# A change to a kernel

A Trainium2 kernel in raw Bass. Each change is traced through the code before it is run; then its result is given, and at the end why.

## The inputs

From the reference program:

~~~python
D_MODEL = 1024
BATCH = 1
SEQ = 256
DEPTH = 1
HEAD_DIM = 64
NSA_HEADS = D_MODEL // 128
NSA_KV_HEADS = 2
NSA_GROUP = NSA_HEADS // NSA_KV_HEADS
CMP_LEN = 32
CMP_STRIDE = 16
CMP_HIDDEN = 4 * HEAD_DIM
SLC_BLOCK = 64
SLC_TOPN = 16
WINDOW = 512
Q_BLOCK = 128
NSA_BRANCHES = 3
POOL_WINDOWS = (2, 4, 8, 16)
POOL_WIDTH = D_MODEL // 4
POOL_GROUP_DIM = POOL_WIDTH // 4
CONV_WIDTH = D_MODEL // 4
CONV_K = 3
N_BRANCHES = 3
NSA_Q_DIM = NSA_HEADS * HEAD_DIM
NSA_KV_DIM = 6 * NSA_KV_HEADS * HEAD_DIM
NSA_GATE_DIM = NSA_HEADS * NSA_BRANCHES
MERGE_GATE_DIM = N_BRANCHES * D_MODEL
IN_SIZES = (NSA_Q_DIM, NSA_KV_DIM, NSA_GATE_DIM, POOL_WIDTH, CONV_WIDTH, CONV_WIDTH, CONV_WIDTH, MERGE_GATE_DIM)
IN_DIM = NSA_Q_DIM + NSA_KV_DIM + NSA_GATE_DIM + POOL_WIDTH + 3 * CONV_WIDTH + MERGE_GATE_DIM
N_EXPERT_GROUPS = 4
EXPERTS_PER_GROUP = 8
N_EXPERTS = N_EXPERT_GROUPS * EXPERTS_PER_GROUP
EXPERT_TOP_K = 2
D_EXPERT = D_MODEL // 4
RMS_EPS = 1e-6
NEG_INF = -1e30
def setup_inputs(seed: int = 0) -> dict:
    key = jax.random.key(seed)
    ks = jax.random.split(key, 24)
    nrm = lambda k, shape, s: jax.random.normal(k, shape, jnp.float32) * s
    L, D = DEPTH, D_MODEL
    return {
        'x': nrm(ks[0], (BATCH, SEQ, D), 1.0),
        'norm1_g': 1.0 + nrm(ks[1], (L, D), 0.02),
        'w_in': nrm(ks[2], (L, D, IN_DIM), D ** -0.5),
        'cmp_pe': nrm(ks[3], (L, 2, CMP_LEN, HEAD_DIM), 0.1),
        'cmp_w1': nrm(ks[4], (L, 2, CMP_LEN * HEAD_DIM, CMP_HIDDEN), (CMP_LEN * HEAD_DIM) ** -0.5),
        'cmp_w2': nrm(ks[5], (L, 2, CMP_HIDDEN, HEAD_DIM), CMP_HIDDEN ** -0.5),
        'w_nsa_proj': nrm(ks[6], (L, NSA_Q_DIM, D), NSA_Q_DIM ** -0.5),
        'pool_w': nrm(ks[7], (L, len(POOL_WINDOWS), POOL_GROUP_DIM, POOL_GROUP_DIM), POOL_GROUP_DIM ** -0.5),
        'pool_scale': 1.0 + nrm(ks[8], (L, POOL_WIDTH), 0.02),
        'w_pool_proj': nrm(ks[9], (L, POOL_WIDTH, D), POOL_WIDTH ** -0.5),
        'conv_w': nrm(ks[10], (L, CONV_K, CONV_WIDTH), CONV_K ** -0.5),
        'w_conv_proj': nrm(ks[11], (L, CONV_WIDTH, D), CONV_WIDTH ** -0.5),
        'w_o': nrm(ks[12], (L, D, D), D ** -0.5),
        'norm2_g': 1.0 + nrm(ks[13], (L, D), 0.02),
        'router_group_w': nrm(ks[14], (L, D, N_EXPERT_GROUPS), D ** -0.5),
        'router_group_b': nrm(ks[15], (L, N_EXPERT_GROUPS), 0.01),
        'router_expert_w': nrm(ks[16], (L, D, N_EXPERTS), D ** -0.5),
        'router_expert_b': nrm(ks[17], (L, N_EXPERTS), 0.01),
        'expert_w1': nrm(ks[18], (L, N_EXPERTS, D, D_EXPERT), D ** -0.5),
        'expert_w3': nrm(ks[19], (L, N_EXPERTS, D, D_EXPERT), D ** -0.5),
        'expert_w2': nrm(ks[20], (L, N_EXPERTS, D_EXPERT, D), D_EXPERT ** -0.5),
        'final_norm_g': 1.0 + nrm(ks[21], (D,), 0.02),
    }
def setup_inputs(seed=0):
    import zlib
    import numpy as np
    out = dict(_drawn_inputs(seed))
    spreads = {}
    factors = {'pool_scale': 4.603,
     'router_group_b': 48.552,
     'router_expert_b': 28.335,
     'final_norm_g': 7.575,
     'cmp_pe': 5.253,
     'norm2_g': 3.387}
    for name, (base, spread) in spreads.items():
        noise = np.random.default_rng([zlib.crc32(name.encode()), seed]).standard_normal(out[name].shape)
        drawn = base * np.exp(spread * noise) if base else spread * noise
        out[name] = __import__('jax').numpy.asarray(drawn.astype(out[name].dtype))
    for name, factor in factors.items():
        out[name] = (out[name] * factor).astype(out[name].dtype)
    return out
~~~

## The kernel

This version passes the check below. Parts that the changes do not touch are left out, as marked.

~~~python
from contextlib import ExitStack
import concourse.bass as bass
from concourse import mybir
ALU = mybir.AluOpType
ACT = mybir.ActivationFunctionType
AX = mybir.AxisListType
F32 = mybir.dt.float32
F32R = mybir.dt.float32r
I32 = mybir.dt.int32
P = 128
D = 1024
T = 256
NT = T // P
KT = D // P
HD = 64
HEADS = 8
KVG = 2
REP = HEADS // KVG
# ... lines 19 to 23 left out
GROUPS, PER_GROUP = 4, 8
NE = GROUPS * PER_GROUP
ROWS = 1 + GROUPS
RC = ROWS * PER_GROUP
HID = D // 4
HT = HID // P
QC = D // 4
NQT = D // QC
PIECES = ((0, 256), (256, 512), (512, 768), (768, 896), (896, 1024))
NP = len(PIECES)
CAP = 32
EB = P // CAP
NB = NE // EB
EPS = 1e-6
NEG = -1e30
SLOT = 2048
SLOTS = 24
# ... lines 41 to 49 left out
HALF = D // 2
# ... lines 51 to 66 left out
MAXPASS = T // CAP
# ... lines 68 to 87 left out
K_CB = K_FOLD2 + RC
# ... lines 89 to 94 left out
def build(nc, x, params, consts, front, projs, small, wgrp, vecs, routerw, routerb, experts, out):
    with ExitStack() as ctx:
# ... lines 97 to 100 left out
        def over(name, shape, base, at=0):
            return nc.alloc_sbuf_tensor_at(name, shape, F32, offset=start[base] + 4 * at)
        def sem(name):
            return ctx.enter_context(nc.semaphore(name))
        bank = [ctx.enter_context(nc.psum_tensor(f"bank{i}", [P, 512], F32)) for i in range(8)]
        h = sb("h", [P, NT, D])
        con = sb("con", [P, K_DIST])
        prm = sb("prm", [P, PR_N])
        ring = sb("ring", [P, SLOTS, SLOT])
        stat = sb("stat", [P, 64])
        part = {s: over(f"part{s}", [P, SLOT], "ring", s * SLOT) for s in range(SET_A, SET_B + 4)}
        xs = over("xs", [P, NT, D], "ring", SLOT_PROJHI * SLOT)
        xhi = over("xhi", [P, KT, T], "ring", SLOT_XHI * SLOT)
        xlo = over("xlo", [P, KT, T], "ring", SLOT_XLO * SLOT)
        merged = over("merged", [P, NT, D], "ring", SLOT_MERGED * SLOT)
        qT = over("qT", [P, REP, T], "ring", SLOT_Q * SLOT)
        conf = over("conf", [P, K_N - K_DIST], "ring", SLOT_Q * SLOT + REP * T)
# ... lines 118 to 122 left out
        vbd = sb("vbd", [P, KVG, REP * HD])
        pcs = sb("pcs", [P, 4, NT * HEADS])
        att = over("att", [P, SLOT], "ring", SLOT_ATT * SLOT)
        sPT1 = sb("sPT1", [P, 3 * P])
        qcur = sb("qcur", [P, T])
        hidg = over("hidg", [P, 4, 2 * NCMP], "qcur")
        hidu = over("hidu", [P, 4, 2 * NCMP], "qcur", 8 * NCMP)
# ... lines 130 to 135 left out
        oT = over("oT", [P, REP, T], "ring", SLOT_O * SLOT)
        gab = sb("gab", [P, 2, 512])
        wg = sb("wg", [P, 2, P])
        mixed = over("mixed", [P, 2, 2, T], "ring", SLOT_MIX * SLOT)
        rw = sb("rw", [P, KT, HD])
        rb = sb("rb", [P, RC])
        kT = kv[:, 0:2 * T].rearrange("p (b t) -> p b t", b=2)
        vN = kv[:, 2 * T:4 * T].rearrange("p (b t c) -> p b t c", b=2, t=NT)
        ga, gb = gab[:, 0], gab[:, 1]
# ... lines 145 to 155 left out
        mixhi = over("mixhi", [P, 1024], "ring", SLOT_MIX * SLOT + 1024)
        mixlo = over("mixlo", [P, 1024], "ring", SLOT_MIX * SLOT)
        projhi = over("projhi", [P, 2, PROJ], "ring", SLOT_PROJHI * SLOT)
        projlo = over("projlo", [P, 2, PROJ], "ring", SLOT_PROJ * SLOT)
        osplit = over("osplit", [P, 2, 4, T], "ring", SLOT_ATT * SLOT)
# ... lines 161 to 169 left out
        pcw = over("pcw", [P, 2, 512], "ring", SLOT_O * SLOT + 1024)
        pc = pcw[:, 0].rearrange("p (a c) -> p a c", c=32)
        pcT = pcw[:, 1].rearrange("p (a q) -> p a q", q=P)
        mhi = over("mhi", [P, KT, T], "ring", SLOT_XHI * SLOT)
        mlo = over("mlo", [P, KT, T], "ring", SLOT_XLO * SLOT)
        routed = over("routed", [P, 3, NT, NE], "wg")
        comb, mask, rank = routed[:, 0], routed[:, 1], routed[:, 2]
# ... lines 177 to 184 stand in the diff
        selw = otmp[:].rearrange("p (t e j) -> p t e j", t=NT, e=EB)
# ... lines 186 to 196 stand in the diff
        rslot = stat[:, 40:41]
        ident = con[:, K_ID:K_ID + P]
        dist = conf[:, 0:3 * P]
        tri = con[:, K_TRI:K_TRI + P]
        ones = con[:, K_ONE:K_ONE + P]
        iota = con[:, K_IOTA:K_IOTA + CAP]
        cbias = con[:, K_CB:K_CB + NT * HEADS * 16].rearrange("p (a c) -> p a c", c=16)
# ... lines 204 to 207 left out
        fold2 = con[:, K_FOLD2:K_FOLD2 + RC]
# ... lines 209 to 227 left out
        ssq_done = sem("ssq_done")
# ... lines 229 to 308 left out
        count_full = sem("count_full")
        sel_done = sem("sel_done")
        cmb_full = sem("cmb_full")
        cmb_done = sem("cmb_done")
        xg_full = sem("xg_full")
        xg0_done = sem("xg0_done")
        xg1_done = sem("xg1_done")
        hid1_full = sem("hid1_full")
# ... lines 317 to 322 stand in the diff
        dve_fin = sem("dve_fin")
        act_fin = sem("act_fin")
        comb_done = sem("comb_done")
        comb_in = sem("comb_in")
        comb_ready = sem("comb_ready")
        hT_full = sem("hT_full")
        hT_done = sem("hT_done")
        hn_done = sem("hn_done")
        rank_done = sem("rank_done")
        sel_step = sem("sel_step")
        def rows(ap):
# ... lines 334 to 344 left out
        def raw(n, half):
            return ring[:, slot(n, half)]
# ... lines 347 to 356 left out
        def floats(n):
            return KT // 2 * VGC if n == CH_VG else SLOT
        def proj(i):
            return ring[:, SLOT_PROJ, (i % 2) * PROJ:(i % 2 + 1) * PROJ]
        def landed(eng, n, half):
            eng.wait_ge(chunk_in[slot(n, half)], 16 * (len(before(n)) + 1))
        def have_high(act, n, half):
            landed(act, n, half)
            c = floats(n)
            nc.scalar.copy(high(n, half)[:, 0:c].bitcast(F32R), raw(n, half)[:, 0:c]).then_inc(hi_done, 1)
        def have_low(dve, n, half):
            c = floats(n)
            dve.wait_ge(hi_done, splits(n, half))
            nc.vector.tensor_tensor(low(n, half)[:, 0:c].bitcast(F32R), raw(n, half)[:, 0:c], high(n, half)[:, 0:c], ALU.subtract).then_inc(split_done, 1)
        def xT(k):
            return bank[(0, 1, 2, 3, 6, 7, 5, 5)[k]][:, (k == 7) * T:((k == 7) + 1) * T]
# ... lines 373 to 379 stand in the diff
        def sum_of_piece(t, p):
            c0, c1 = PIECES[p]
            return summed(t, c0 // QC)[:, c0 % QC:c0 % QC + c1 - c0]
        block = ctx.enter_context(nc.Block())
        @block.sync
        def _(sp):
            for t in range(NT):
                sp.dma_start(h[:, t], x[t * P:(t + 1) * P]).then_inc(x_in[t], 16)
# ... lines 388 to 405 left out
            def slots_of(c):
                return ring[:, AT[c]:AT[c] + 2].rearrange("p s c -> p (s c)")
            def early(first, end):
                for c in range(first, end):
                    sp.dma_start(ring[:, c], single(c)).then_inc(expert_in[c // 2], 16)
# ... lines 411 to 478 left out
            for c in range(SLOTS, SLOTS + SINGLES):
                sp.wait_ge(expert_used, GIVEN + earlier(c) + 1)
                sp.dma_start(ring[:, AT[c]], single(c)).then_inc(expert_in[AT[c] // 2] if c % 2 else single_in, 16)
# ... lines 482 to 485 left out
            for c, f, sem_in in ((NC - 2, slice(0, ECHUNK), expert_in[AT[NC - 2] // 2]), (NC - 1, slice(0, half), last_half_in),
                                 (NC - 1, slice(half, ECHUNK), last_in)):
                sp.wait_ge(expert_used, GIVEN + earlier(c) + 1)
                sp.dma_start(ring[:, AT[c], f], single(c)[:, f]).then_inc(sem_in, 16)
            sp.wait_ge(passes_done, 1)
            passes = sp.value_load(npass[0:1, 0:1], min_val=1, max_val=MAXPASS)
            rounds = experts.rearrange("(r b) q p c -> r b q p c", b=ROUND)
            with sp.Fori(1, passes * (NB // ROUND)) as r:
                for c in range(0, NC - 2, 2):
                    sp.wait_ge(expert_used, r * NC + (GIVEN + earlier(c + 1) + 1))
                    sp.dma_start(slots_of(c), rounds[bass.ds(r % (NB // ROUND), 1), c // NQ, c % NQ // 2]
                                 .rearrange("o p c -> (o p) c")).then_inc(expert_in[AT[c] // 2], 16)
                for c, f, sem_in in ((NC - 2, slice(0, ECHUNK), expert_in[AT[NC - 2] // 2]), (NC - 1, slice(0, half), last_half_in),
                                     (NC - 1, slice(half, ECHUNK), last_in)):
                    sp.wait_ge(expert_used, r * NC + (GIVEN + earlier(c) + 1))
                    o = c % 2 * ECHUNK
                    sp.dma_start(ring[:, AT[c], f], rounds[bass.ds(r % (NB // ROUND), 1), c // NQ, c % NQ // 2, :, o + f.start:o + f.stop]
                                 .rearrange("o p c -> (o p) c")).then_inc(sem_in, 16)
            sp.wait_ge(expert_used, passes * (NC * NB // ROUND) + (GIVEN - NQ + 2))
            sp.dma_start(fing[:], vecs.to_broadcast([P, D])).then_inc(vec_in, 16)
            for half, t in ((0, 0), (0, 1), (1, 0)):
                c = slice(half * HALF, (half + 1) * HALF)
# ... lines 508 to 511 left out
        def _(pool):
# ... lines 513 to 517 left out
            nc.gpsimd.memset(vbd[:], 0.0).then_inc(zeros_set, 1)
            nc.gpsimd.memset(stat[:, 32:34], -0.5).then_inc(zeros_set, 1)
# ... lines 520 to 523 left out
            def step(ins):
                steps[0] += 1
                ins.then_inc(pool_step, 1)
                pool.wait_ge(pool_step, steps[0])
            def rstd(col, done):
                nc.gpsimd.tensor_tensor(stat[:, col + 2:col + 4], stat[:, col:col + 2], stat[:, 32:34], ALU.pow).then_inc(done, 1)
            def half_means(first, col, before, done):
                pool.wait_ge(ssq_done, before + NT)
                step(nc.gpsimd.tensor_scalar(stat[:, col:col + 2], stat[:, first:first + 2], EPS, None, ALU.add))
                pool.wait_ge(ssq_done, before + 2 * NT)
                step(nc.gpsimd.tensor_tensor(stat[:, col:col + 2], stat[:, col:col + 2], stat[:, first + 2:first + 4], ALU.add))
                rstd(col, done)
            for t in range(NT):
                pool.wait_ge(ssq_done, t + 1)
                step(nc.gpsimd.tensor_scalar(stat[:, 20 + t:21 + t], stat[:, t:t + 1], EPS, None, ALU.add))
                nc.gpsimd.tensor_tensor(stat[:, 22 + t:23 + t], stat[:, 20 + t:21 + t], stat[:, 32:33], ALU.pow).then_inc(rstd_done, 1)
            pool.wait_ge(small_in, 64)
            pool.wait_ge(prm_in, 16)
            step(nc.gpsimd.tensor_tensor(rw[:], rw[:], prm[:, PR_G2:PR_G2 + KT].unsqueeze(2).to_broadcast([P, KT, HD]), ALU.mult))
            for n in range(2):
                pool.wait_ge((poolT_done, conv_done)[n], 1)
                step(nc.gpsimd.tensor_copy(mixhi[:, 512 * n:512 * n + 512].bitcast(F32R), flat(mixed[:, n])))
                nc.gpsimd.tensor_tensor(mixlo[:, 512 * n:512 * n + 512].bitcast(F32R), flat(mixed[:, n]), mixhi[:, 512 * n:512 * n + 512],
                                        ALU.subtract).then_inc(mix_split, 1)
            half_means(4, 24, NT, rstd_done)
            pool.wait_ge(comb_in, 1)
            step(nc.gpsimd.tensor_tensor(of_tile(c1)[:, :, 1:ROWS], of_tile(weight)[:, :, 1:ROWS],
                                         first.rearrange("p (t c) -> p t c", t=NT)[:, :, 0:GROUPS], ALU.mult))
            step(nc.gpsimd.tensor_tensor(of_tile(c2)[:, :, 1:ROWS], of_tile(c1)[:, :, 1:ROWS], of_tile(e2)[:, :, 1:ROWS], ALU.mult))
            for t in range(NT):
                for share, c, oh in ((share1, c1, first), (share2, c2, second_of)):
                    ins = nc.gpsimd.tensor_tensor(share[:, t].rearrange("p (g e) -> p g e", g=GROUPS),
                                                  rows(oh)[:, t * ROWS + 1:(t + 1) * ROWS],
# ... lines 557 to 564 stand in the diff
                act.sem_inc(s1, 1)
            act.dma_start(prm[:], params).then_inc(prm_in, 16)
            act.wait_ge(zeros_set, 9)
            nc.scalar.activation(squares[:, 0:2], stat[:, 32:34], ACT.Square).then_inc(warm_done, 1)
            act.wait_ge(warm_done, 1)
            for t in range(NT):
                act.wait_ge(x_in[t], 16)
                nc.scalar.activation(squares[:, t * D:(t + 1) * D], h[:, t], ACT.Square,
                                     scale=D ** -0.5, accum_out=stat[:, t:t + 1]).then_inc(ssq_done, 1)
            def q_high(half, pair):
# ... lines 575 to 579 left out
                nc.scalar.copy(hi.bitcast(F32R), r).then_inc(hi_done, 1)
            def x_high(k):
                act.wait_ge(xT_full, k + 1 if k < 6 else KT)
                nc.scalar.activation(xhi[:, k].bitcast(F32R), xT(k), ACT.Copy,
                                     scale=prm[:, PR_G1 + k:PR_G1 + k + 1]).then_inc(xhi_done, 1)
# ... lines 585 to 602 left out
            act.dma_start(flat(rw[:]), routerw).then_inc(small_in, 16)
            act.dma_start(rb[:], routerb.to_broadcast([P, RC])).then_inc(small_in, 16)
# ... lines 605 to 611 left out
            nc.scalar.copy(flat(kT), bank[1][:]).then_inc(kk_done, 1)
            have_high(act, CH_UH, 1)
            act.wait_ge(vg_full, 1)
            for t in range(NT):
                nc.scalar.copy(vN[:, :, t], bank[2 + t][:, 0:2 * P].rearrange("p (b c) -> p b c", b=2))
                ins = nc.scalar.activation(gts[:, t], bank[2 + t][:, 2 * P:VGC], ACT.Tanh, scale=0.5)
            ins.then_inc(vg_done, 1)
            have_high(act, CH_BC, 0)
            for a in range(2):
                if a:
                    have_high(act, CH_BC, 1)
                    act.wait_ge(h_full, 1)
                    nc.scalar.copy(flat(convh), bank[1][:]).then_inc(ch_done, 1)
                act.wait_ge(hidp_full, 2 * a + 2)
                nc.scalar.copy(hidp[:, a], bank[6 + a][:, 0:2 * P]).then_inc(hidp_done, 1)
            have_high(act, CH_MG, 0)
            have_high(act, CH_MG, 1)
            def projection_high(i):
# ... lines 630 to 632 left out
                nc.scalar.copy(projhi[:, i % 2].bitcast(F32R), proj(i)).then_inc(projhi_done, 1)
            projection_high(0)
            def exps(n):
# ... lines 636 to 639 left out
                nc.scalar.activation(sP[:, u % 2, 0:P], sS[:, u % 2, 0:P], ACT.Exp,
                                     bias=smx[:, u % 2, 0:1], accum_out=ssum[:, u, 0:1])
                nc.scalar.activation(sP[:, u % 2, P:3 * P], sS[:, u % 2, P:3 * P], ACT.Exp,
                                     bias=smx[:, u % 2, 1:2], accum_out=ssum[:, u, 1:2]).then_inc(p_done, 1)
            def take_pT(n):
# ... lines 645 to 647 left out
                nc.scalar.copy(sPT[n % 2], bank[6][:, 0:3 * P]).then_inc(pT_done, 1)
            def gate_tanh(n, t):
# ... lines 650 to 657 left out
                nc.scalar.activation(dst, bank[t][:], ACT.Tanh, scale=0.5).then_inc(g_done, 1)
            for i in range(N_LOOP):
# ... lines 660 to 670 left out
                if i == 1:
                    act.wait_ge(gelu_in, 1)
                    nc.scalar.activation(hidu[:], hidu[:], ACT.Tanh, scale=GELU_C).then_inc(tanh_done, 1)
# ... lines 674 to 678 left out
            nc.scalar.copy(scT[:, 0:T], bank[5][:, 0:T])
            nc.scalar.copy(scT[:, T:2 * T], bank[7][:, 0:T]).then_inc(scT_done, 1)
# ... lines 681 to 687 left out
            nc.scalar.copy(flat(pcT), bank[7][:]).then_inc(pcT_done, 1)
            have_high(act, CH_NSA, 1)
            for n in range(2):
                act.wait_ge(o_done, n + 1)
                nc.scalar.activation(flat(ohi[:, 2 * n:2 * n + 2]).bitcast(F32R), flat(oT[:, 2 * n:2 * n + 2]), ACT.Copy,
                                     scale=0.5).then_inc(ohi_done, 1)
# ... lines 694 to 696 left out
            def merged_high(a, t):
                act.wait_ge(tr_full, NT * a + t + 1)
                nc.scalar.copy(mhi[:, 4 * a:4 * a + 4, t * P:(t + 1) * P].bitcast(F32R),
# ... lines 700 to 707 left out
            def square(n):
                t, half = n % 2, n // 2
                act.wait_ge(h_done, n + 1)
                nc.scalar.activation(bank[n][:], h[:, t, half * 512:(half + 1) * 512], ACT.Square,
                                     scale=D ** -0.5, accum_out=stat[:, 4 + n:5 + n]).then_inc(ssq_done, 1)
            def h2T_part(n):
                act.wait_ge(h2T_full, n + 1)
                nc.scalar.copy(h2T[n], bank[4 + n][:]).then_inc(h2T_done[n // 2], 1)
# ... lines 716 to 722 left out
            nc.scalar.copy(lgT, bank[0][:, 0:T]).then_inc(lgT_done, 1)
# ... lines 724 to 727 left out
            def gathered_copy(b):
                act.wait_ge(xg_full, b * 2 + 2)
                for k in range(4):
                    ins = nc.scalar.activation(xgT[:, k], bank[2][:, k * P:(k + 1) * P], ACT.Copy, scale=prm[:, PR_G2 + k:PR_G2 + k + 1])
                ins.then_inc(xg0_done, 1)
            def hidden(after):
                act.wait_ge(hid1_full, after)
                act.wait_ge(cmb_done, after)
                nc.scalar.activation(sl1, bank[0][:, 0:HID], ACT.Silu, scale=rslot).then_inc(silu_done, 1)
                act.wait_ge(hT_full, after)
# ... lines 738 to 744 stand in the diff
            ins.then_inc(xg0_done, 1)
            act.wait_ge(passes_done, 1)
            passes = act.value_load(npass[0:1, 0:1], min_val=1, max_val=MAXPASS)
            with act.Fori(0, passes * NB - 1) as b:
                hidden(b + 1)
                for p in range(NP):
                    second_copy(b + 1, p)
                gathered_copy(b + 1)
            blocks = passes * NB
# ... lines 754 to 774 stand in the diff
                nc.scalar.activation(fin[:, 1, c], fin[:, 1, c], ACT.Copy, scale=stat[:, 31:32]).then_inc(act_fin, 1)
            act.wait_ge(act_fin, 2)
            act.dma_start(out[P:2 * P, HALF:D], fin[:, 1, HALF:D]).then_inc(out_done, 16)
        @block.vector
        def _(dve):
            for s1 in (hn_done,):
                dve.sem_inc(s1, 1)
            counted = [0]
            def step(ins):
                counted[0] += 1
                ins.then_inc(dve_step, 1)
                dve.wait_ge(dve_step, counted[0])
            def scale_x(t, half):
                dve.wait_ge(rstd_done, t + 1)
                c = slice(half * HALF, (half + 1) * HALF)
                nc.vector.tensor_scalar(xs[:, t, c], h[:, t, c], stat[:, 22 + t:23 + t], None, ALU.mult).then_inc(scaled, 1)
            def q_low(half, pair):
                dve.wait_ge(hi_done, 4 * half + pair + 1)
                r, hi, lo = q_pair(half, pair)
                nc.vector.tensor_tensor(lo.bitcast(F32R), r, hi, ALU.subtract).then_inc(split_done, 1)
            def x_low(k):
                dve.wait_ge(xhi_done, k + 1 if k < 6 else KT)
                nc.vector.scalar_tensor_tensor(xlo[:, k].bitcast(F32R), xT(k), prm[:, PR_G1 + k:PR_G1 + k + 1], xhi[:, k],
                                               ALU.mult, ALU.subtract).then_inc(xnT_done, 1)
# ... lines 799 to 829 left out
            for a in range(2):
                for g in range(KVG):
                    src = shf[:, a, g, 0:CMP_STRIDE * (NCMP + 1)].rearrange("p (c j z) -> p j c z", j=CMP_STRIDE // 2, z=2)
                    for hi in range(2):
                        ins = nc.vector.tensor_tensor(
# ... lines 835 to 837 left out
                            ALU.add)
# ... lines 839 to 842 left out
            step(nc.vector.tensor_scalar(gts[:], gts[:], 1.0, 0.5, ALU.add, ALU.mult))
# ... lines 844 to 849 left out
            step(nc.vector.tensor_tensor(s2[:, :, PAD:], upad[:, :, PAD:], upad[:, :, PAD - 1:-1], ALU.add))
            dve.wait_ge(con_in, 32)
            step(nc.vector.tensor_tensor(s4[:, :, PAD:], s2[:, :, PAD:], s2[:, :, PAD - 2:-2], ALU.add))
            nc.vector.tensor_tensor(pooled[0:HD, 0], s2[0:HD, 0, PAD:], icnt[0:HD, 0], ALU.mult)
            step(nc.vector.tensor_tensor(pooled[HD:P, 0], s4[HD:P, 0, PAD:], icnt[HD:P, 0], ALU.mult))
            step(nc.vector.tensor_tensor(s2[:, 1, PAD:], s4[:, 1, PAD:], s4[:, 1, PAD - 4:-4], ALU.add))
            nc.vector.tensor_tensor(pooled[0:HD, 1], s2[0:HD, 1, PAD:], icnt[0:HD, 1], ALU.mult)
            step(nc.vector.tensor_tensor(s4[HD:P, 1, PAD:], s2[HD:P, 1, PAD:], s2[HD:P, 1, PAD - 8:-8], ALU.add))
            step(nc.vector.tensor_tensor(pooled[HD:P, 1], s4[HD:P, 1, PAD:], icnt[HD:P, 1], ALU.mult))
            nc.vector.tensor_tensor(pooled, pooled, upad[:, :, PAD:], ALU.subtract).then_inc(pooled_done, 1)
            have_low(dve, CH_MG, 0)
            have_low(dve, CH_MG, 1)
            def projection_low(i):
                dve.wait_ge(projhi_done, i + 1)
                nc.vector.tensor_tensor(projlo[:, i % 2].bitcast(F32R), proj(i), projhi[:, i % 2], ALU.subtract).then_inc(proj_split, 1)
            def scores(n):
# ... lines 866 to 870 left out
                step(nc.vector.scalar_tensor_tensor(sS[:, u % 2], dist, con[:, K_SL + i + g * REP:K_SL + i + g * REP + 1],
                                                    bank[4 + u % 2][:, 0:3 * P], ALU.mult, ALU.add))
                nc.vector.tensor_reduce(smx[:, u % 2, 0:1], sS[:, u % 2, 0:P], AX.X, ALU.max, negate=True)
                nc.vector.tensor_reduce(smx[:, u % 2, 1:2], sS[:, u % 2, P:3 * P], AX.X, ALU.max,
# ... lines 875 to 885 left out
            def merge(n, t):
                dve.wait_ge(g_done, NT * n + t + 1)
                dve.wait_ge(y_full, NT * n + t + 1)
                cols = slice(HALF, D) if n in (2, 3, 5) else slice(0, HALF)
# ... lines 890 to 892 left out
                if n in (0, 2):
                    nc.vector.scalar_tensor_tensor(m, gate, 1.0, y, ALU.add, ALU.mult).then_inc(merge_done, 1)
                else:
                    step(nc.vector.scalar_tensor_tensor(gate, gate, 1.0, y, ALU.add, ALU.mult))
                    nc.vector.tensor_tensor(m, m, gate, ALU.add).then_inc(merge_done, 1)
# ... lines 898 to 900 left out
            def convolved():
# ... lines 902 to 904 left out
                for tap in range(CONV_K):
                    for a in range(2):
# ... lines 907 to 910 left out
                        else:
                            ins = nc.vector.scalar_tensor_tensor(convT[:, a], z, w, convT[:, a], ALU.mult, ALU.add)
# ... lines 913 to 923 left out
            def gelu_argument():
                dve.wait_ge(hid_done, 1)
                step(nc.vector.tensor_tensor(hidu[:], hidg[:], hidg[:], ALU.mult))
                step(nc.vector.tensor_scalar(hidu[:], hidu[:], 0.044715, 1.0, ALU.mult, ALU.add))
                nc.vector.tensor_tensor(hidu[:], hidu[:], hidg[:], ALU.mult).then_inc(gelu_in, 1)
            def gelu_product():
                dve.wait_ge(tanh_done, 1)
                for g in range(KVG):
                    c = slice(g * NCMP, (g + 1) * NCMP)
                    ins = nc.vector.scalar_tensor_tensor(hidT[:, :, g, 0:NCMP], hidu[:, :, c], 1.0, hidg[:, :, c], ALU.add, ALU.mult)
# ... lines 934 to 967 left out
            for r in range(REP):
                ins = nc.vector.tensor_scalar(vbd[32 * r:32 * r + 32, :, r * HD:(r + 1) * HD],
# ... lines 970 to 976 left out
            step(nc.vector.tensor_tensor(pcx, bank[6][:].rearrange("p (a c) -> p a c", c=32)[:, :, 0:16], cbias, ALU.add))
            step(nc.vector.tensor_reduce(pcs[:, 0], pcx, AX.X, ALU.max))
            nc.vector.tensor_tensor(pcx, pcx, pcs[:, 0].unsqueeze(2).to_broadcast([P, NT * HEADS, 16]),
                                    ALU.subtract).then_inc(csub_done, 1)
            have_low(dve, CH_MG + 5, 1)
            dve.wait_ge(cexp_done, 1)
            step(nc.vector.tensor_reduce(pcs[:, 1], pcx, AX.X, ALU.add))
# ... lines 984 to 987 left out
            for t in range(NT):
                a = slice(t * HEADS, (t + 1) * HEADS)
# ... lines 990 to 992 left out
            for n in range(2):
                dve.wait_ge(oc_full, n + 1)
                o = flat(oT[:, 2 * n:2 * n + 2])
                nc.vector.tensor_tensor(o, o, bank[4 + n][:], ALU.add).then_inc(o_done, 1)
            for n in range(2):
                dve.wait_ge(ohi_done, n + 1)
                nc.vector.scalar_tensor_tensor(flat(olo[:, 2 * n:2 * n + 2]).bitcast(F32R), flat(oT[:, 2 * n:2 * n + 2]), 0.5,
                                               flat(ohi[:, 2 * n:2 * n + 2]), ALU.mult, ALU.subtract).then_inc(oT_done, 1)
            have_low(dve, CH_NSA, 1)
            have_low(dve, CH_WO, 0)
            def merged_low(a, t):
                dve.wait_ge(mhi_done, NT * a + t + 1)
                nc.vector.tensor_tensor(mlo[:, 4 * a:4 * a + 4, t * P:(t + 1) * P].bitcast(F32R),
                                        bank[(6, 4)[a] + t][:].rearrange("p (k q) -> p k q", q=P),
                                        mhi[:, 4 * a:4 * a + 4, t * P:(t + 1) * P], ALU.subtract).then_inc(mlo_done, 1)
# ... lines 1008 to 1018 left out
            for n in range(4):
# ... lines 1020 to 1022 left out
                nc.vector.tensor_tensor(hv, hv, bank[n][:], ALU.add).then_inc(h_done, 1)
# ... lines 1024 to 1029 left out
            for t in range(NT):
                ins = nc.vector.scalar_tensor_tensor(lg[:, t * RC:(t + 1) * RC], bank[3][:, t * RC:(t + 1) * RC], stat[:, 26 + t:27 + t], rb[:],
                                                     ALU.mult, ALU.add)
            step(ins)
            rk = rk8.unsqueeze(1).to_broadcast([P, NT * ROWS, PER_GROUP])
            def first_largest(top, gap, key, big, of, vals, inc):
                step(nc.vector.tensor_reduce(top, rows(vals), AX.X, ALU.max))
                ins = nc.vector.tensor_tensor(rows(gap), rows(vals), per_row(top), ALU.subtract)
# ... lines 1038 to 1042 left out
                step(nc.vector.scalar_tensor_tensor(rows(key), rows(gap), 0.0, rk, ALU.is_equal, ALU.mult))
                step(nc.vector.tensor_reduce(big, rows(key), AX.X, ALU.max))
                step(nc.vector.tensor_tensor(rows(of), rows(key), per_row(big), ALU.is_equal))
            first_largest(top1, gap1, key1, big1, first, lg, True)
            step(nc.vector.scalar_tensor_tensor(left, first, NEG, lg, ALU.mult, ALU.add))
            first_largest(top2, gap2, key2, big2, second_of, left, False)
            nc.vector.tensor_tensor(behind, top2, top1, ALU.subtract).then_inc(sub_done, 1)
            step(nc.vector.tensor_tensor(both, first, second_of, ALU.add))
            nc.vector.tensor_tensor(mask.rearrange("p t (g e) -> p t g e", g=GROUPS),
                                    both.rearrange("p (t r e) -> p t r e", t=NT, r=ROWS)[:, :, 1:ROWS],
                                    first.rearrange("p (t c) -> p t c", t=NT)[:, :, 0:GROUPS].unsqueeze(3).to_broadcast([P, NT, GROUPS, PER_GROUP]),
                                    ALU.mult).then_inc(mask_done, 1)
            dve.wait_ge(exp_done, 1)
            step(nc.vector.tensor_reduce(total[:, 0:NT], gexp, AX.X, ALU.add))
            dve.wait_ge(exp_done, 2)
            step(nc.vector.tensor_scalar(weight, e2, 1.0, None, ALU.add))
# ... lines 1059 to 1062 left out
            def count_passes():
                dve.wait_ge(count_full, 1)
                step(nc.vector.tensor_reduce(pcnt[:, 0:1], bank[0][:, 0:NE], AX.X, ALU.max))
                step(nc.vector.tensor_scalar(pcnt[:, 8:8 + MAXPASS], steps_of_cap, pcnt[:, 0:1], None, ALU.is_lt))
                step(nc.vector.tensor_reduce(pcnt[:, 1:2], pcnt[:, 8:8 + MAXPASS], AX.X, ALU.add))
                step(nc.vector.tensor_scalar(pcnt[:, 2:3], pcnt[:, 1:2], float(NB // ROUND), -1.0, ALU.mult, ALU.add))
# ... lines 1069 to 1076 left out
                nc.vector.tensor_tensor(selw, sel, comb[:, :, bass.ds(bb * EB, EB)].unsqueeze(3).to_broadcast([P, NT, EB, CAP]),
                                        ALU.mult).then_inc(sel_done, 1)
            def select(b, bb):
                select_tokens(rank, bb)
                select_weights(b, bb)
            def gathered(b):
                dve.wait_ge(xg_full, b * 2 + 2 + 1)
                nc.vector.tensor_tensor(xgT[:, 4:8], bank[2][:].rearrange("p (k s) -> p k s", k=4),
# ... lines 1085 to 1094 stand in the diff
            dve.wait_ge(xg_full, 2)
            nc.vector.tensor_tensor(xgT[:, 2:4], bank[3][:, 0:2 * P].rearrange("p (k s) -> p k s", k=2),
                                    prm[:, PR_G2 + 2:PR_G2 + 4].unsqueeze(2).to_broadcast([P, 2, P]), ALU.mult).then_inc(xg1_done, 1)
            select_weights(0, 0)
            dve.wait_ge(passes_done, 1)
            passes = dve.value_load(npass[0:1, 0:1], min_val=1, max_val=MAXPASS)
            with dve.Fori(0, passes) as rnd:
                with dve.Fori(0, NB - 1) as bb:
                    b = rnd * NB + bb
# ... lines 1104 to 1106 left out
                b = rnd * NB + (NB - 1)
                gathered(b)
                nc.vector.tensor_scalar(rank, rank, float(CAP), None, ALU.subtract).then_inc(rank_done, 1)
                dve.wait_ge(rank_done, rnd + 1)
                select(b + 1, 0)
                through(b)
            dve.wait_ge(vec_in, 16)
            def gain(p, c, sums, squares_done):
# ... lines 1115 to 1128 stand in the diff
                if c.start != 512:
                    ins.then_inc(dve_fin, 1)
        @block.tensor
        def _(pe):
            mm = nc.tensor.matmul
            pe.sem_inc(ye_full, NP)
            pe.sem_inc(expert_used, GIVEN)
            pe.sem_inc(comb_done, NP)
# ... lines 1137 to 1182 left out
            for t in range(NT):
                for k in range(KT):
                    w = parts(CH_VG, k // 4, VGC)
                    cols = slice(t * P, (t + 1) * P)
# ... lines 1187 to 1190 left out
            def compress(a):
                for half in range(2):
                    landed(pe, (CH_CK, CH_CV)[a], half)
                    w = raw((CH_CK, CH_CV)[a], half).rearrange("p (j c) -> p j c", j=8)
                    for j in range(8):
                        r = slice(32 * (j % 4), 32 * (j % 4) + 32)
# ... lines 1197 to 1224 left out
            def s_unit(n):
                i, u = n // 4, n % 4
                g, b = u % 2, u // 2
                rows = slice(g * HD, (g + 1) * HD)
                if n >= 2:
                    pe.wait_ge(s_max, n - 1)
                for t in range(NT):
                    ins = mm(bank[4 + u % 2][:, t * P:(t + 1) * P + t * P], qT[rows, i, t * P:(t + 1) * P],
                             kT[rows, b, 0:(t + 1) * P], start=True, stop=True)
# ... lines 1234 to 1243 left out
            def pv_units(i, b):
# ... lines 1245 to 1249 left out
                for kt in range(NT):
                    for g in range(KVG):
                        d = slice(g * HD, (g + 1) * HD)
                        q, p = (slice(0, T), slice(0, T)) if kt == 0 else (slice(P, T), slice(2 * P, 3 * P))
                        ins = mm(bank[7][d, q], vN[:, b, kt, d], sPT[g][:, p], start=(b == 0 and kt == 0), stop=(b == 1 and kt == 1))
                ins.then_inc(pv_full, 1)
            def gate(n, half, t):
# ... lines 1257 to 1260 left out
                cols = slice(t * P, (t + 1) * P)
# ... lines 1262 to 1270 left out
            def mixed_part(n, t):
# ... lines 1272 to 1277 left out
                cols = slice(t * P, (t + 1) * P)
# ... lines 1279 to 1314 left out
            for g in range(KVG):
                rows = slice(g * HD, (g + 1) * HD)
                for r in range(REP):
                    ins = mm(bank[(5, 7)[g]][32 * r:32 * r + 32, 0:T], kcT[rows], qT[rows, r], start=True, stop=True)
# ... lines 1319 to 1337 left out
            for r in range(REP):
                for g in range(KVG):
                    ins = mm(bank[4 + r // 2][g * HD:(g + 1) * HD, (r % 2) * T:(r % 2 + 1) * T], vbd[:, g, r * HD:(r + 1) * HD],
# ... lines 1341 to 1346 left out
            def nsa(a, t):
# ... lines 1348 to 1352 left out
                cols = slice(t * P, (t + 1) * P)
# ... lines 1354 to 1366 left out
            def output(n, k):
                t, half = n % 2, n // 2
                whi, wlo = parts(CH_WO + k // 4, k // 2 % 2, D)
                cols, wc = slice(t * P, (t + 1) * P), slice(half * 512, (half + 1) * 512)
# ... lines 1371 to 1400 left out
            pe.wait_ge(ssq_done, NT + 1)
            for k in range(KT):
                pe.wait_ge(h2T_done[k // 4], 2)
                ins = mm(bank[0][HD * (k % 2):HD * (k % 2) + HD, 0:T], rw[:, k], h2T[k // 2][:, (k % 2) * T:(k % 2 + 1) * T], start=(k < 2), stop=(k >= KT - 2))
            ins.then_inc(lgT_full, 1)
            pe.wait_ge(lgT_done, 1)
            pe.wait_ge(ssq_done, NT + 4)
            for t in range(NT):
                ins = mm(bank[3][:, t * RC:(t + 1) * RC], lgT[:, t * P:(t + 1) * P], fold2, start=True, stop=True)
# ... lines 1410 to 1412 left out
            for qt in (2, 3):
                for t in range(NT):
                    mm(summed(t, qt), ident, h[:, t, qt * QC:(qt + 1) * QC], start=(t == 0), stop=False)
# ... lines 1416 to 1421 left out
            def expert(j, q, e):
                return ring[:, AT[j * NQ + q], e * 512:(e + 1) * 512]
            def second_weights(j, p, ht, e):
                c0, c1 = PIECES[p]
                w = ring[:, AT[j * NQ + NQ1 + c0 // QC], HT * EB * (c0 % QC):HT * EB * (c0 % QC + c1 - c0)]
# ... lines 1427 to 1450 left out
            passes = pe.value_load(npass[0:1, 0:1], min_val=1, max_val=MAXPASS)
            def round_of_blocks(bb, last):
                for j in range(ROUND):
                    b = bb * ROUND + j
                    pe.wait_ge(hn_done, b + 1)
                    for q in range(NQ1):
# ... lines 1457 to 1472 left out
                        if q == 2:
# ... lines 1474 to 1477 left out
                            for t in range(NT):
                                ins = mm(bank[1][:, T:T + 1], flat(sel[:, t]), stat[:, 26 + t:27 + t], start=(t == 0), stop=(t == NT - 1))
# ... lines 1480 to 1487 left out
                    pe.wait_ge(cmb_done, b + 1)
# ... lines 1489 to 1495 left out
                    def second(p):
                        if j == ROUND - 1 and p == NP - 2:
                            pe.wait_ge(last_half_in, bb * 16 + 16)
                        else:
                            have_expert(bb, j, NQ1 + PIECES[p][0] // QC)
                        for ht in range(HT):
                            for e in range(EB):
                                ins = mm(second_out(p, slice(CAP * e, CAP * (e + 1))), hT[:, ht, CAP * e:CAP * (e + 1)],
                                         second_weights(j, p, ht, e), start=(ht == 0), stop=(ht == HT - 1))
                        ins.then_inc(ye_full, 1)
                    def combine(p):
# ... lines 1507 to 1514 stand in the diff
                    if j < ROUND - 1:
# ... lines 1516 to 1532 stand in the diff
                round_of_blocks(bb, False)
            round_of_blocks(pe.value_load(npass[0:1, 1:2], min_val=1, max_val=MAXPASS * (NB // ROUND) - 1), True)
def constants():
    import numpy as np
    c = np.zeros((P, K_N), np.float32)
    q = np.arange(P)[:, None]
    far = np.float32(-1e34)
    c[:, K_ID:K_ID + P] = np.eye(P)
# ... lines 1541 to 1562 left out
    c[:, K_FOLD2:K_CB] = q % HD == np.arange(RC)[None, :]
    c[:, K_RK:K_RK + PER_GROUP] = PER_GROUP - np.arange(PER_GROUP)
    return c
def kernel(**inputs):
# ... lines 1567 to 1576 left out
    wq = w_in[:, 0:o_kv].reshape(D, KVG, REP, HD).transpose(0, 2, 1, 3).reshape(D, HEADS * HD)
    front = np.zeros((N_CHUNKS, 2, P, SLOT), np.float32)
# ... lines 1579 to 1582 left out
    def gate(i, c0, n):
        return w_in[:, o_m + i * D + c0:o_m + i * D + c0 + n]
    k_cmp, v_cmp, k_slc, v_slc, k_win, v_win = (w_in[:, o_kv + P * i:o_kv + P * (i + 1)] for i in range(6))
    put(CH_Q, wq)
    front[CH_Q] = front[CH_Q].reshape(2, P, 2, SLOT // 2).transpose(0, 2, 1, 3).reshape(2, P, SLOT)
# ... lines 1588 to 1597 left out
    put(CH_NSA, a["w_nsa_proj"][0].reshape(KVG, REP, HD, D).transpose(1, 0, 2, 3).reshape(HEADS * HD, D))
# ... lines 1599 to 1607 left out
    w1 = a["expert_w1"][0].reshape(NB, EB, NQ1, P, HID)
    w3 = a["expert_w3"][0].reshape(NB, EB, NQ1, P, HID)
    w2 = a["expert_w2"][0].reshape(NB, EB, HT, P, NQT, QC)
    by_column = w2.transpose(0, 4, 3, 2, 1, 5).copy()
    by_column[:, NQT - 1] = by_column[:, NQT - 1].reshape(NB, P, HT * EB, 2, QC // 2).transpose(0, 1, 3, 2, 4).reshape(NB, P, HT, EB, QC)
    experts = np.concatenate([
        np.concatenate([w1, w3], axis=4).transpose(0, 2, 3, 1, 4).reshape(NB, NQ1, P, ECHUNK),
        by_column.reshape(NB, NQ2, P, ECHUNK)], axis=1)
    experts = experts.reshape(NB, NQ // 2, 2, P, ECHUNK).transpose(0, 1, 3, 2, 4).reshape(NB, NQ // 2, P, 2 * ECHUNK)
    arrays = {
# ... lines 1618 to 1625 left out
        "routerw": tiles(np.concatenate([np.pad(a["router_group_w"][0], ((0, 0), (0, PER_GROUP - GROUPS))), a["router_expert_w"][0],
                                            np.zeros((D, HD - RC), np.float32)], axis=1)),
# ... lines 1628 to 1635 left out
    args.append(nc.dram_tensor("out_y", (T, D), F32, kind="ExternalOutput").ap())
    build(nc, *args)
    r = run(nc, [feed], core_ids=[0])
    return r.results[0]["out_y"].reshape(1, T, D)
~~~

## The check

Each version is built for the chip and then run in the instruction-level simulator with its race detector on. The run must end, and the outputs must be finite and agree with the reference within bounds. A version can fail by a data race, a semaphore race, a deadlock, NaN or inf, wrong values, a read of memory that it has not written, or a refusal by the build. The simulator fills memory that was never written with NaN and refuses most reads of bytes that still belong to an earlier tile. The race detector takes semaphore waits and drains, with what follows from them, as order. Queue order serves between TensorE's matmuls and transposes, except in the row-tile case below; on another engine it does not order a compute instruction's write after an earlier compute instruction's read, whatever the distance. It also counts as data races, when nothing orders them, two engines on one PSUM bank and 32-partition quadrant, reads included; two matmuls from different row tiles of one tiling mode into one bank and quadrant; and two Pool instructions in which different Q7 cores both read or both write the same 16 partitions, the cores being counted from each operand's start partition. A wait on an engine's compute instruction covers its earlier compute instructions. Most reads of SBUF or PSUM bytes last written under another tensor's name are refused, padding included.

## Change 1, to the kernel above

~~~diff
--- before.py
+++ after.py
@@ -177,8 +177,11 @@
         fin = over("fin", [P, NT, D], "ring", 12 * SLOT)
         fing = over("fing", [P, D], "ring", 13 * SLOT)
         last_squares = over("last_squares", [P, NT, D], "ring", 14 * SLOT)
+        act_squares = over("act_squares", [P, NT, D], "ring", 15 * SLOT)
         xgT = kv[:].rearrange("p (k s) -> p k s", k=KT)
-        yN = gab[:].rearrange("p a c -> p (a c)")
+        yN = over("yN", [P, D], "gab")[:]
+        ylo = (over("ylo0", [P, QC], "rw"), over("ylo1", [P, QC], "rw", QC))
+        gflat = gab[:].rearrange("p a c -> p (a c)")
         h2T = [kv[:, 0:512], kv[:, 512:1024], ga, gb]
         squares = over("squares", [P, KT * T], "ring", SLOT_XLO * SLOT)
         sel = qcur[:].rearrange("p (t e j) -> p t e j", t=NT, e=EB)
@@ -186,11 +189,12 @@
         vflat = vbd[:].rearrange("p g c -> p (g c)")
         lgT = qcur[:]
         lg, gap1, key1, left, gap2, key2 = [kv[:, i * NT * RC:(i + 1) * NT * RC] for i in range(6)]
-        first, second_of, both = [yN[:, i * NT * RC:(i + 1) * NT * RC] for i in range(3)]
+        first, second_of, both = [gflat[:, i * NT * RC:(i + 1) * NT * RC] for i in range(3)]
         top1, big1, top2, big2, behind, e2, weight, c1, c2, total = [vflat[:, 256 + 16 * i:256 + 16 * i + NT * ROWS] for i in range(10)]
         gexp = vflat[:, 416:432].rearrange("p (t e) -> p t e", t=NT)
         share1, share2 = [vflat[:, i * NT * NE:(i + 1) * NT * NE].rearrange("p (t e) -> p t e", t=NT) for i in range(2)]
-        cmbT = vflat[:, 0:256]
+        cmbT = over("cmbT", [P, T], "vbd")[:]
+        share = stat[:, 41:42]
         hN = vflat[:, 256:512]
         sl1 = cw2[:].rearrange("p a c -> p (a c)")
         hT = hidT[:].rearrange("p a g c -> p (a g c)").rearrange("p (k s) -> p k s", k=HT)
@@ -317,6 +321,7 @@
         silu_done = sem("silu_done")
         ye_full = sem("ye_full")
         yn_done = sem("yn_done")
+        ylo_done = sem("ylo_done")
         gained = sem("gained")
         means_done = sem("means_done")
         rstd_last = sem("rstd_last")
@@ -373,7 +378,9 @@
         def columns(p):
             return slice(*PIECES[p])
         def second_out(p, rows):
-            return bank[(0, 3)[p % 2]][rows, 0:PIECES[p][1] - PIECES[p][0]]
+            return bank[(0, 3, 0, 3, 1)[p]][rows, 0:PIECES[p][1] - PIECES[p][0]]
+        def low_out(p):
+            return ylo[p % 2][:, 0:PIECES[p][1] - PIECES[p][0]]
         def summed(t, qt):
             c = t * QC if qt > 1 else qt * QC
             return bank[4 + t if qt < 2 else 4 + qt][:, c:c + QC]
@@ -557,8 +564,9 @@
                                                   of_tile(c)[:, t, 1:ROWS].unsqueeze(2).to_broadcast([P, GROUPS, PER_GROUP]), ALU.mult)
             step(ins)
             nc.gpsimd.tensor_tensor(flat(comb), flat(share1), flat(share2), ALU.add).then_inc(comb_ready, 1)
-            pool.wait_ge(means_done, 2)
-            nc.gpsimd.tensor_tensor(stat[:, 30:32], stat[:, 28:30], stat[:, 32:34], ALU.pow).then_inc(rstd_last, 1)
+            for t in range(NT):
+                pool.wait_ge(means_done, 2 + t)
+                nc.gpsimd.tensor_tensor(stat[:, 30 + t:31 + t], stat[:, 28 + t:29 + t], stat[:, 32:33], ALU.pow).then_inc(rstd_last, 1)
         @block.scalar
         def _(act):
             for s1 in (hT_done, yn_done):
@@ -738,7 +746,7 @@
                 nc.scalar.copy(flat(hT), bank[1][:, 0:HT * P]).then_inc(hT_done, 1)
             def second_copy(after, p):
                 act.wait_ge(ye_full, after * NP + (p + 1))
-                nc.scalar.copy(yN[:, columns(p)], second_out(p, slice(0, P))).then_inc(yn_done, 1)
+                nc.scalar.activation(yN[:, columns(p)].bitcast(F32R), second_out(p, slice(0, P)), ACT.Copy, scale=share).then_inc(yn_done, 1)
             act.wait_ge(xg_full, 1)
             for k in range(2):
                 ins = nc.scalar.activation(xgT[:, k], bank[2][:, k * P:(k + 1) * P], ACT.Copy, scale=prm[:, PR_G2 + k:PR_G2 + k + 1])
@@ -754,21 +762,19 @@
             def last_square(n, t):
                 p, b = ((1, bank[4 + t][:]), (2, bank[6][:, t * QC:(t + 1) * QC]), (4, bank[7][:, t * QC:(t + 1) * QC]))[n]
                 act.wait_ge(comb_done, passes * (NP * NB) + (p + 1))
-                nc.scalar.activation(last_squares[:, t, (0, 512, 768)[n]:(512, 768, D)[n]], b, ACT.Square,
+                nc.scalar.activation(act_squares[:, t, (0, 512, 768)[n]:(512, 768, D)[n]], b, ACT.Square,
                                      scale=D ** -0.5, accum_out=stat[:, 12 + NT * n + t:13 + NT * n + t]).then_inc(ssq_done, 1)
             hidden(blocks)
             second_copy(blocks, 0)
             second_copy(blocks, 1)
+            second_copy(blocks, 2)
             last_square(0, 0)
-            last_square(0, 1)
-            second_copy(blocks, 2)
-            last_square(1, 0)
-            last_square(1, 1)
             second_copy(blocks, 3)
             second_copy(blocks, 4)
-            last_square(2, 0)
-            last_square(2, 1)
-            act.wait_ge(rstd_last, 1)
+            for n in (1, 2):
+                for t in range(NT):
+                    last_square(n, t)
+            act.wait_ge(rstd_last, 2)
             for half in range(2):
                 c = slice(half * 512, (half + 1) * 512)
                 act.wait_ge(gained, (1, 3)[half])
@@ -1085,10 +1091,16 @@
                                         prm[:, PR_G2 + 4:PR_G2 + 8].unsqueeze(2).to_broadcast([P, 4, P]), ALU.mult).then_inc(xg1_done, 1)
                 dve.wait_ge(cmb_full, b + 1)
                 nc.vector.tensor_copy(rslot, bank[1][:, T:T + 1])
-                nc.vector.tensor_copy(cmbT, bank[1][:, 0:T]).then_inc(cmb_done, 1)
+                nc.vector.tensor_scalar(cmbT.bitcast(F32R), bank[1][:, 0:T], 0.0, None, ALU.is_gt)
+                nc.vector.tensor_reduce(share, bank[1][:, 0:T], AX.X, ALU.add).then_inc(cmb_done, 1)
             def through(b):
                 dve.wait_ge(silu_done, b + 1)
                 nc.vector.scalar_tensor_tensor(hN, bank[0][:, HID:2 * HID], rslot, sl1, ALU.mult, ALU.mult).then_inc(hn_done, 1)
+                for p in range(NP):
+                    dve.wait_ge(yn_done, b * NP + (p + 1) + 1)
+                    dve.wait_ge(comb_done, b * NP + (p - 2 + 1 + NP))
+                    nc.vector.scalar_tensor_tensor(low_out(p).bitcast(F32R), second_out(p, slice(0, P)), share, yN[:, columns(p)],
+                                                   ALU.mult, ALU.subtract).then_inc(ylo_done, 1)
             select_tokens(ranks, 0)
             count_passes()
             step(nc.vector.tensor_copy(rank, ranks))
@@ -1115,14 +1127,19 @@
                 dve.wait_ge(comb_done, passes * (NP * NB) + (p + 1))
                 dve.wait_ge(ssq_done, squares_done)
                 nc.vector.tensor_tensor(fin[:, 1, c], sums, fing[:, c], ALU.mult).then_inc(gained, 1)
-            gain(1, slice(0, 512), bank[5][:], 3 * NT + NT)
-            gain(2, slice(512, 768), summed(1, 2), 3 * NT + 2 * NT)
-            dve.wait_ge(ssq_done, 3 * NT + 2 * NT)
+            dve.wait_ge(comb_done, passes * (NP * NB) + 2)
+            half_row = last_squares[:, 1, 512:D]
+            step(nc.vector.tensor_copy(half_row, bank[5][:]))
+            step(nc.vector.scalar_tensor_tensor(last_squares[:, 1, 0:512], half_row, 1.0 / D, half_row, ALU.mult, ALU.mult,
+                                                accum_out=stat[:, 13:14]))
+            gain(1, slice(0, 512), half_row, 3 * NT)
+            gain(2, slice(512, 768), summed(1, 2), 3 * NT + 3)
             nc.vector.scalar_tensor_tensor(stat[:, 28:30], stat[:, 12:14], EPS, stat[:, 14:16], ALU.add, ALU.add).then_inc(means_done, 1)
-            dve.wait_ge(ssq_done, 3 * NT + 3 * NT)
             dve.wait_ge(means_done, 1)
-            nc.vector.tensor_tensor(stat[:, 28:30], stat[:, 28:30], stat[:, 16:18], ALU.add).then_inc(means_done, 1)
-            gain(4, slice(768, D), summed(1, 3), 3 * NT + 3 * NT)
+            for t in range(NT):
+                dve.wait_ge(ssq_done, 3 * NT + 4 + t)
+                nc.vector.tensor_tensor(stat[:, 28 + t:29 + t], stat[:, 28 + t:29 + t], stat[:, 16 + t:17 + t], ALU.add).then_inc(means_done, 1)
+            gain(4, slice(768, D), summed(1, 3), 3 * NT + 5)
             dve.wait_ge(rstd_last, 1)
             for c, sums in ((slice(0, 512), bank[4][:]), (slice(512, 768), summed(0, 2)), (slice(768, D), summed(0, 3))):
                 ins = nc.vector.scalar_tensor_tensor(fin[:, 0, c], sums, stat[:, 30:31], fing[:, c], ALU.mult, ALU.mult)
@@ -1507,8 +1524,11 @@
                         pe.wait_ge(yn_done, b * NP + (p + 1) + 1)
                         if p != NP - 2:
                             pe.sem_inc(expert_used, 1)
+                        pe.wait_ge(ylo_done, b * NP + (p + 1))
                         for t in range(NT):
-                            ins = mm(sum_of_piece(t, p), cmbT[:, t * P:(t + 1) * P], yN[:, columns(p)],
+                            onehot = cmbT[:, t * P:(t + 1) * P].bitcast(F32R)
+                            mm(sum_of_piece(t, p), onehot, yN[:, columns(p)].bitcast(F32R), start=False, stop=False)
+                            ins = mm(sum_of_piece(t, p), onehot, low_out(p).bitcast(F32R),
                                      start=False, stop=last and j == ROUND - 1 and (p == 1 or p in (2, NP - 1) and t == NT - 1))
                         ins.then_inc(comb_done, 1)
                     second(0)
@@ -1516,17 +1536,15 @@
                         gather(3)
                     second(1)
                     combine(0)
+                    second(2)
+                    combine(1)
+                    second(3)
                     if j < ROUND - 1:
-                        second(2)
-                        combine(1)
-                        second(3)
                         combine(2)
+                        second(4)
                     else:
-                        combine(1)
-                        second(2)
+                        second(4)
                         combine(2)
-                        second(3)
-                    second(4)
                     combine(3)
                     combine(4)
             with pe.Fori(0, passes * (NB // ROUND) - 1) as bb:
~~~

### Trace

1. The diff, in order.
- `act_squares` is new, over ring slot 15.
- `yN` becomes its own tensor over `gab`. `ylo0` and `ylo1` lie over `rw`. `gflat` keeps the name `gab` and carries `first, second_of, both`.
- `cmbT` becomes its own tensor over `vbd`; `share = stat[:, 41:42]`.
- Semaphore `ylo_done` is new.
- `second_out` puts piece 4 in bank 1 instead of bank 0; `low_out` is new.
- Pool runs `pow` per tile and increments `rstd_last` twice.
- `second_copy` scales by `share` and writes float32r.
- The ScalarE tail drops `last_square(0, 1)`, is reordered, and waits for `rstd_last` 2.
- `gathered` writes a one-hot `cmbT` and `share`. `through` adds five low-part instructions.
- The VectorE tail squares bank 5 itself.
- `combine` waits on `ylo_done` and issues two matmuls per tile.
- The TensorE order of `second` and `combine` changes.

2. Names and sizes. `rw` holds KT × HD = 512 floats, and two QC = 256 tiles fit exactly. `cmbT` covers floats 0:256 of `vbd`, clear of `hN` at 256:512. `yN` is written by `second_copy` before `through` or `combine` reads it. `ylo` is written in `through` before `combine`. `share1` and `share2` are read under `vbd` before `comb_ready`; `cmbT` follows `cmb_full`, which needs `selw` and therefore `comb`. Column 41 of `stat` sits beside `rslot` at 40 and no printed line uses it otherwise. `last_squares` stays over slot 14 and `act_squares` over slot 15, so the two engines write separate bytes.

3. Counts of `ylo_done`. For b = 0 VectorE waits for `yn_done` 2..6 (preset 1) and `comb_done` 4, 5, 6, 7, 8 (preset 5). The wait for p is met by `combine(p-2)`, the last reader of `ylo[p % 2]`; p = 0 and p = 1 wait for the previous block's `combine(3)` and `combine(4)`. `combine(p)` waits for `ylo_done >= 5b + p + 1`. For the last block, b = NB·passes − 1 = 31 at one pass, the waits are 156..160, and `through` runs 32 times, giving 160. The chain is `second(p)`, `second_copy`, low part, `combine(p)`; low part 2 needs `combine(0)`, which TensorE issues before `second(2)`. Low part 4 needs `combine(2)`, issued in both branches before `combine(3)`. There is no cycle inside a block. Lines 1104 to 1106 and most of 1457 to 1495 are left out, so the cycle test across blocks covers printed waits only.

4. Banks 0, 3 and 1 in the expert loop. Does `second(p+2)` overwrite a bank that VectorE still reads? `second(2)` follows `combine(0)` and `second(3)` follows `combine(1)`; each of those waited on `ylo_done`. ScalarE and VectorE read the same bank in turn, ordered by the `yn_done` wait. `second(4)` now writes bank 1, whose readers are the `hT` copy and `gathered`. `second` consumes `hT`, and `pe.wait_ge(cmb_done, b + 1)` stands earlier in the block; `cmb_done` rides on the last of the three bank 1 readers. The next block's writes to banks 0, 1 and 3 come after `combine(4)` with `ylo_done >= 5b + 5`. The body of `gather(3)` is left out.

5. `share`. ScalarE reads it after `act.wait_ge(cmb_done, after)`. VectorE reads it in `through` after `silu_done`, which follows that same wait. The rewrite in `gathered(b+1)` waits on `xg_full` at 2b + 5. With `gather(3)` issued after `second(0)` of block b+1... the printed condition `j < ROUND - 1` and the count show only that the increment comes from TensorE; which gather gives 2b + 5 is left out. Program order on VectorE puts `gathered(b+1)` after `through(b)`, whose last `yn_done` wait, `yn_done >= 5b + 6`, covers ScalarE's reads. VectorE's own read of `share` in low part 4 and TensorE's read of `cmbT` are covered only if that `xg_full` or `cmb_full` increment follows `combine(4)` of block b. The `sel` matmuls at `q == 2` belong to block b+1's own round, after `combine(4)`, so `cmb_full >= b + 2` closes it if it is raised there.

6. Values. Each slot row of bank 1 holds one token's weight, so the row sum is that weight and `is_gt` 0 gives the one-hot. High plus low restores `share × y`. An empty slot gives share 0 and a zero row. For tile 1, `(half_row × 1/D) × half_row` summed equals the old `Square` with scale D^-0.5.

7. `ssq_done` in the tail. The base is NT + 4 = 6 = 3·NT. Increments: `last_square(0,0)` 7, (1,0) 8, (1,1) 9, (2,0) 10, (2,1) 11. `gain(2)` waits for 9, which covers both bank 6 squares and columns 12, 14, 15; column 13 is covered by `step`. The loop waits for 10 and 11 for columns 16 and 17. `means_done` reaches 2 and 3, matching Pool's `2 + t`. Bank 5 is read by VectorE alone after `comb_done` +2. Banks 4, 6, 7 are read by VectorE after counts 9 and 11. All counts agree.

8. The Pool pair. For t = 0: `pool.wait_ge(means_done, 2)`, then `pow` reads `stat[:, 28:29]` and `stat[:, 32:33]`, writes column 30. For t = 1 the wait is on `means_done` 3, raised by VectorE, which has not waited on `rstd_last` yet. Nothing orders the two Pool instructions. Do different Q7 cores share 16 partitions? All operands start at partition 0, so core k serves partitions 16k..16k+15 in both, as the Trainium skill's "GPSIMD Engine Reference" states. Columns 30 and 31 differ, and column 32 is only read. This closes. `rstd_last` 1 serves tile 0 on VectorE; ScalarE waits for 2 before reading column 31.

9. The VectorE mean loop. Iteration t = 1 touches column 29, written before `dve.wait_ge(means_done, 1)`; Pool's first read touches column 28 only. `fing` is covered by `vec_in`. Slot 14 writes follow `comb_done` +2; slot 15 writes follow the same count. Do slots 14 or 15 still hold weights that `second(2..4)` of the last block reads? `AT` is left out. Slot 14 was written at that count before; slot 15 is new, and its columns 0:512 are written after `second_copy(blocks, 2)`, which does not cover `second(3)` and `second(4)`. This stays open.

10. Legality. float32r matmuls write partitions 0..127 at 256 or 128 columns, with both operands float32r and written as float32r. `scalar_tensor_tensor` takes one PSUM tensor, an SBUF tensor and an SBUF pointer, all starting at partition 0. The accumulation flags keep `start=False`, and `stop` stays on the last matmul. `expert_used` is still raised after the `yn_done` wait.

11. Weighing. No printed line gives a certain fault. The riskiest new access is the TensorE write of `second(4)` into bank 1, closed against `gathered` by `pe.wait_ge(cmb_done, b + 1)`, against the `hT` copy by the wait for the `hT` that `second` consumes, and, for the next block, by `pe.wait_ge(ylo_done, b * NP + (p + 1))`. The remaining doubts are slot 15 against `AT` and the unseen gathers, both possible data races. The forecast is a pass.

Verdict before the run: it passes the check (chance of passing: 66 in 100).

### Result

The version passed the check. It also gave the right result on a Trainium2 chip.

## Why change 1 passed

A near version was refused by the build:

~~~text
AssertionError: scalar_tensor_tensor: in0 and in1 cannot both be in PSUM; an instruction reads at most one non-scalar input from PSUM (copy one to SBUF first)
  line 1652, in kernel: build(nc, *args)
  line 783, in build: @block.vector
  line 1130, in _: step(nc.vector.scalar_tensor_tensor(last_squares[:, 1, 0:512], bank[5][:], 1.0 / D, bank[5][:], ALU.mult, ALU.mult,
~~~

From that version to this one:

~~~diff
--- before.py
+++ after.py
@@ -178,4 +178,5 @@
         fing = over("fing", [P, D], "ring", 13 * SLOT)
         last_squares = over("last_squares", [P, NT, D], "ring", 14 * SLOT)
+        act_squares = over("act_squares", [P, NT, D], "ring", 15 * SLOT)
         xgT = kv[:].rearrange("p (k s) -> p k s", k=KT)
         yN = over("yN", [P, D], "gab")[:]
@@ -762,5 +763,5 @@
                 p, b = ((1, bank[4 + t][:]), (2, bank[6][:, t * QC:(t + 1) * QC]), (4, bank[7][:, t * QC:(t + 1) * QC]))[n]
                 act.wait_ge(comb_done, passes * (NP * NB) + (p + 1))
-                nc.scalar.activation(last_squares[:, t, (0, 512, 768)[n]:(512, 768, D)[n]], b, ACT.Square,
+                nc.scalar.activation(act_squares[:, t, (0, 512, 768)[n]:(512, 768, D)[n]], b, ACT.Square,
                                      scale=D ** -0.5, accum_out=stat[:, 12 + NT * n + t:13 + NT * n + t]).then_inc(ssq_done, 1)
             hidden(blocks)
@@ -1128,7 +1129,9 @@
                 nc.vector.tensor_tensor(fin[:, 1, c], sums, fing[:, c], ALU.mult).then_inc(gained, 1)
             dve.wait_ge(comb_done, passes * (NP * NB) + 2)
-            step(nc.vector.scalar_tensor_tensor(last_squares[:, 1, 0:512], bank[5][:], 1.0 / D, bank[5][:], ALU.mult, ALU.mult,
+            half_row = last_squares[:, 1, 512:D]
+            step(nc.vector.tensor_copy(half_row, bank[5][:]))
+            step(nc.vector.scalar_tensor_tensor(last_squares[:, 1, 0:512], half_row, 1.0 / D, half_row, ALU.mult, ALU.mult,
                                                 accum_out=stat[:, 13:14]))
-            gain(1, slice(0, 512), bank[5][:], 3 * NT)
+            gain(1, slice(0, 512), half_row, 3 * NT)
             gain(2, slice(512, 768), summed(1, 2), 3 * NT + 3)
             nc.vector.scalar_tensor_tensor(stat[:, 28:30], stat[:, 12:14], EPS, stat[:, 14:16], ALU.add, ALU.add).then_inc(means_done, 1)
~~~

The place most likely to break is the new sum of squares that VectorE forms for the first half of tile 1, whose sums lie in PSUM `bank[5]`. Squaring with `scalar_tensor_tensor` takes the same values as both inputs. The near version wrote `scalar_tensor_tensor(last_squares[:, 1, 0:512], bank[5][:], 1.0 / D, bank[5][:], ...)`, and the build refused it: "in0 and in1 cannot both be in PSUM". The rule is in the message, and the Trainium skill's "PSUM — Partial Sum Buffer" agrees: VectorE takes at most one tensor input from PSUM, and given two, the chip reads the second as zeros without an error.

This version keeps the rule with `step(nc.vector.tensor_copy(half_row, bank[5][:]))`. Both inputs are then `half_row` in SBUF, and `step` orders the read after the copy.

The copy lands in `last_squares[:, 1, 512:D]`, the columns that ScalarE's `last_square(1, 1)` and `last_square(2, 1)` used as scratch (512:768 and 768:D). No printed wait orders those writes after VectorE's reads of `half_row`, so moving them to `act_squares` over slot 15 likely prevents a data race there (not run).

The new low-part instruction in `through` reads only one PSUM tensor, `second_out(p, slice(0, P))`; `share` and `yN` are in SBUF.

The trace in hindsight. Steps 3, 4 and 7 carried the forecast, and the counts of step 7 recount correctly. Step 3's figures for the last block are false: EB = 128 / 32 = 4 and NB = 32 / 4 = 8, so at one pass the last block is b = 7, its waits on `ylo_done` are 36..40, and `through` runs 8 times, giving 40; the two sides still agree. Step 3 also missed that low part 0 writes `ylo0`, whose last reader is the previous block's `combine(4)`, while its `comb_done` wait reaches only `combine(3)`; the `yn_done` wait covers it, because `second(0)` follows `combine(4)` on TensorE. Step 10 checked one PSUM input only for the low part and never named the `half_row` copy as the guard. Step 2's "`last_squares` stays over slot 14 and `act_squares` over slot 15" holds: each is NT × D = 2048 floats per partition, one SLOT. Step 9's "Pool's first read touches column 28 only" omits column 32, which VectorE does not write there. Steps 3, 4, 5 and 9 rested on left-out lines (the gathers, `AT`). The pass settles slot 15 and the gather ordering for the race detector; the chip run gave the right result.

To carry over. When a change moves a square or product of matmul sums onto VectorE, count the PSUM tensor inputs of each new instruction: one at most, so the other must be in SBUF first, here by a copy. Then check that the copy's destination is not scratch that another engine still writes.
